# A change to a kernel

A Trainium2 kernel in raw Bass. Each change is traced through the code before it is run; then its result is given, and at the end why.

## The inputs

From the reference program:

~~~python
D_MODEL = 1024
BATCH = 1
SEQ = 512
DEPTH = 2
GLA_HEADS = 4
GLA_DK = 64
GLA_DV = 128
GLA_GATE_RANK = 16
GLA_GATE_TEMP = 16.0
GLA_CHUNK = 64
NSA_HEADS = 8
NSA_KV_GROUPS = 2
NSA_HPG = NSA_HEADS // NSA_KV_GROUPS
NSA_DH = 64
NSA_CMP_BLOCK = 32
NSA_CMP_STRIDE = 16
NSA_CMP_HIDDEN = 128
NSA_SEL_BLOCK = 64
NSA_TOPN = 16
NSA_WINDOW = 512
NSA_QBLOCK = 128
NSA_BRANCHES = 3
SGU_WIDTH = 2 * D_MODEL
SGU_GROUPS = 8
SGU_CHUNK = 128
FFN_HIDDEN = 4 * D_MODEL
NORM_EPS = 1e-6
NEG_BIG = -1e30
POS_BIG = 1e30
EVEN_PROJ_SIZES = (GLA_HEADS * GLA_DK, GLA_HEADS * GLA_DK, GLA_HEADS * GLA_DV, GLA_GATE_RANK, GLA_HEADS * GLA_DV, NSA_HEADS * NSA_DH, NSA_KV_GROUPS * NSA_DH, NSA_KV_GROUPS * NSA_DH, NSA_KV_GROUPS * NSA_DH, NSA_KV_GROUPS * NSA_DH, NSA_KV_GROUPS * NSA_DH, NSA_KV_GROUPS * NSA_DH, NSA_HEADS * NSA_BRANCHES)
EVEN_PROJ_WIDTH = sum(EVEN_PROJ_SIZES)
EVEN_MIX_WIDTH = GLA_HEADS * GLA_DV + NSA_HEADS * NSA_DH
DEPTH_2 = 1
GRID_W = 64
HEAD_DIM = 64
def setup_inputs(seed=0):
    out = dict(first_inputs(seed))
    for name, value in second_inputs(seed + 1).items():
        if name != "x":
            out[name + "_2"] = value
    return out
def setup_inputs(seed=0):
    import zlib
    import numpy as np
    out = dict(_drawn_inputs(seed))
    spreads = {}
    factors = {'nsa_gate_b': 4.689,
     'o_ln_g': 3.8,
     'o_ln_b': 22.564,
     'ln0_b_2': 2.8,
     'b_in_2': 8.0,
     'na_rpb_2': 42.814,
     'swa_sink_2': 64.0,
     'b_out_2': 3.355,
     'ln1_b_2': 2.782,
     'b_ff1_2': 6.871,
     'b_ff2_2': 3.332,
     'ln2_b_2': 2.795}
    for name, (base, spread) in spreads.items():
        noise = np.random.default_rng([zlib.crc32(name.encode()), seed]).standard_normal(out[name].shape)
        drawn = base * np.exp(spread * noise) if base else spread * noise
        out[name] = jnp.asarray(drawn.astype(out[name].dtype))
    for name, factor in factors.items():
        out[name] = (out[name] * factor).astype(out[name].dtype)
    return out
~~~

## The kernel

This version passes the check below. Parts that the changes do not touch are left out, as marked.

~~~python
from contextlib import ExitStack
import numpy as np
import concourse.bass as bass
from concourse import mybir
F32 = mybir.dt.float32
F32R = mybir.dt.float32r
BF16 = mybir.dt.bfloat16
ACT = mybir.ActivationFunctionType
ALU = mybir.AluOpType
AX = mybir.AxisListType
P = 128
T = 512
TB = T // P
D = 1024
KC = D // P
# ... lines 16 to 19 left out
HD = 64
GLA_CHUNK = 64
CMP_BLOCK, CMP_STRIDE, N_CMP = 32, 16, 31
# ... lines 23 to 26 left out
ALPHA = float(2.0 ** 0.25)
# ... lines 28 to 30 left out
BASE, NP = {}, 0
# ... lines 32 to 34 left out
VEC, NV = {}, 0
# ... lines 36 to 38 left out
    VEC[_name] = NV
# ... lines 40 to 45 left out
ITEM, NI = {}, 0
for _name, _n in [("gla", 4), ("nsa", 4), ("sgu", 16), ("ln0", 8), ("na", 4), ("swa", 4), ("mixed", 8), ("ln1", 8)]:
    ITEM[_name] = NI
    NI += _n
UNITS = []
# ... lines 51 to 68 left out
SPREAD = {name: i for i, name in enumerate(["pre0", "post0", "post1", "pre2", "post2", "post3", "mean0", "var0", "mean1",
# ... lines 70 to 88 left out
BESIDE = set(range(BASE["mix2_in"] + 12, BASE["mix2_branch"]))
BANK = [n % 2 if n in BESIDE else n % 4 for n in range(NP)]
BANKS = [{b} for b in BANK]
# ... lines 92 to 101 left out
def build(nc, stream, x, vec, con, rope, cmp_pos, cmp_w1, cmp_w2, gate_w, ln_gb, w_s, b_s, rpb, out, stop=None):
    with ExitStack() as ctx:
        sems = {}
        def sem(name):
            if name not in sems:
                sems[name] = ctx.enter_context(nc.semaphore(name))
            return sems[name]
        place = [16512]
        def keep(name, shape, dt=F32):
            size = int(np.prod(shape[1:])) * (2 if dt == BF16 else 4)
            size = -(-size // 32) * 32
            t = nc.alloc_sbuf_tensor_at(name, shape, dt, offset=place[0])
# ... lines 114 to 119 left out
        xf_at = place[0]
# ... lines 121 to 123 left out
        diag_at = place[0]
# ... lines 125 to 128 left out
        part = nc.alloc_sbuf_tensor_at("part", [P, T], F32, offset=misc_at)
        vecs = keep("vecs", [P, NV])
# ... lines 131 to 138 left out
        def at(name, shape, kb, dt=F32):
            assert shared + int(kb * 1024) + int(np.prod(shape[1:])) * 4 <= nc.sbuf_usable_end, name
            return nc.alloc_sbuf_tensor_at(name, shape, dt, offset=shared + int(kb * 1024))
# ... lines 142 to 157 left out
        n_k = [[at("n_k00", [P, T], 24), nc.alloc_sbuf_tensor_at("n_k01", [P, T], F32, offset=diag_at)],
# ... lines 159 to 161 left out
        c_bl = nc.alloc_sbuf_tensor_at("c_bl", [P, 2, CMP_STEP, 2 * 32], F32, offset=sq_at)
# ... lines 163 to 176 left out
        n_o = at("n_o", [P, TB, 8, HD], 56)
        v_tok = at("v_tok", [P, TB, 2 * D], 0)
        gb = at("gb", [P, 2, 2 * D], 32)
        u = at("u", [P, 2 * KC, T], 48)
        wst = at("wst", [P, 8, P], 80)
        bs = nc.alloc_sbuf_tensor_at("bs", [P, 8 * P], F32, offset=xf_at)
        ropes = at("ropes", [P, 2, T], 0)
        rtmp = at("rtmp", [P, 2, T], 4)
        rtmp2 = at("rtmp2", [P, 2, T], 8)
# ... lines 186 to 195 stand in the diff
        a_s = at("a_s", [P, 2, T], 76)
        w_o = at("w_o", [P, TB, 8, HD], 76)
        sig = at("sig", [P, 2 * KC, T], 32)
        ps = [ctx.enter_context(nc.psum_tensor(f"ps{i}", [P, T], F32)) for i in range(8)]
        ident = cons[:, CON["ident"]:CON["ident"] + P]
        ones = cons[:, CON["ones"]:CON["ones"] + P]
        def col(table, i=0):
            return vecs[:, VEC[table] + i:VEC[table] + i + 1]
        def con_col(name):
# ... lines 205 to 207 left out
        panel_done = sem("panel_done")
        taken = {"act": sem("act_taken"), "dve": sem("dve_taken")}
        setup = sem("setup")
        def act_split(act, n, more=0, panels_more=0):
# ... lines 212 to 215 left out
            if m >= RING:
                act.wait_ge(panel_done, m - RING + 1 + panels_more)
# ... lines 218 to 225 left out
        def pe_free(pe, n, more=0):
            for bank in sorted(BANKS[n]):
                before = [m for m in range(max(0, n - 8), n) if bank in BANKS[m]]
                if before:
                    r = panel_reader(before[-1])
                    pe.wait_ge(taken[r], READS[r][before[-1] + 1] + more)
        def pe_panel(pe, n, operand, ready=None, more=0, free_more=0, blocks=range(KC), bank=None, free=True,
# ... lines 233 to 236 left out
            bank = ps[BANK[n]] if bank is None else bank
            blocks = list(blocks)
            for i, k in enumerate(blocks):
# ... lines 240 to 245 left out
            if last:
                mm.then_inc(panel_done, 1)
        class Chain:
            def __init__(self, eng, name):
                self.eng, self.sem, self.n = eng, sem(name), 0
            def __call__(self, ins):
                self.n += 1
                ins.then_inc(self.sem, 1)
                self.eng.wait_ge(self.sem, self.n)
        def act_item(act, i, dst, src):
            act.wait_ge(sem("xf_ready"), i + 1)
            nc.scalar.activation(dst[:, 0], src, ACT.Copy).then_inc(sem("xhi_ready"), 1)
        def pool_item(pool, i, dst, src):
            pool.wait_ge(sem("xhi_ready"), i + 1)
            nc.gpsimd.tensor_tensor(dst[:, 1], src, dst[:, 0].bitcast(F32), ALU.subtract).then_inc(sem("xlo_ready"), 1)
        def xf_free(dve, i):
            if i >= 4:
                dve.wait_ge(sem("xlo_ready"), i - 3)
        def item_ready(name):
            return (sem("xlo_ready"), ITEM[name])
# ... lines 266 to 269 left out
        def act_squares(act, i, src, wait=None):
# ... lines 271 to 275 left out
        def act_sd(act, i, eps, src=None):
# ... lines 277 to 279 left out
            nc.scalar.activation(stat[:, SD, 0:TB], src, ACT.Sqrt, scale=1.0 / D, bias=con_col(eps))\
                .then_inc(sem("sd_ready"), 1)
        def pe_sum(pe, last):
            for i, src in enumerate((part, last)):
# ... lines 284 to 291 left out
        def pool_squares(pool, i):
            for k in range(1, KC - 1):
                pool.wait_ge(sem("sq_ready"), 8 * i + k + 1)
                pool.wait_ge(sem("sq_summed"), 8 * i + (k if k > 1 else 0))
                nc.gpsimd.tensor_tensor(part[:, :], sq[:, 0] if k == 1 else part[:, :], sq[:, k % 2], ALU.add)\
                    .then_inc(sem("sq_summed"), 2 if k == 1 else 1)
        def pool_chunks(pool, m, src, ready):
            for k in range(1, KC - 1):
# ... lines 300 to 302 left out
                nc.gpsimd.tensor_tensor(part[:, :], src[:, 0] if k == 1 else part[:, :], src[:, k], ALU.add)\
# ... lines 304 to 308 left out
        def dve_diag(dve, chain, src):
            for t in range(TB):
                ins = nc.vector.tensor_scalar(diag[:, t], ident, src[:, t:t + 1], None, ALU.mult)
            ins.then_inc(sem("diag_ready"), 1)
# ... lines 313 to 336 left out
        def dve_between(dve, g_post, r, q, g_pre):
            for k in range(KC + 1):
# ... lines 339 to 344 left out
                if k < KC:
                    dve.wait_ge(sem("post_ready"), 8 * r + k + 1)
                    nc.vector.tensor_tensor(h[:, k], h[:, k], acc[:, k], ALU.add).then_inc(sem("h_ready"), 1)
# ... lines 348 to 360 left out
        def pe_pair(pe, n, ready):
# ... lines 362 to 364 left out
            for k in range(KC):
                pe.wait_ge(ready[0], ready[1] + k + 1)
                for m in (n, n + 1):
                    for w, xx in ((0, 0), (0, 1), (1, 0)):
                        mm = nc.tensor.matmul(ps[BANK[m]][:, :], ring[:, m % RING, w, k * P:(k + 1) * P],
                                              xa[:, k, xx], start=(k == 0 and w == 0 and xx == 0),
                                              stop=(k == KC - 1 and w == 1))
                    if k == KC - 1:
                        mm.then_inc(panel_done, 1)
        def act_items(act, name, dst, src, n=KC, first=0):
            for k in range(n):
                act_item(act, ITEM[name] + k, dst[:, first + k], src(ITEM[name] + k))
        def pool_items(pool, name, dst, src, n=KC, first=0):
            for k in range(n):
                pool_item(pool, ITEM[name] + k, dst[:, first + k], src(ITEM[name] + k))
# ... lines 380 to 383 left out
        def mixed_ready(k):
            return taken["dve"], READS["dve"][BASE["mix2_out"]] + k + 1
# ... lines 386 to 392 left out
        def dve_ln(dve, chain, m, name, g, src=h):
# ... lines 394 to 400 left out
            for k in range(KC):
                i = (ITEM[name] if name else NI) + k
# ... lines 403 to 407 left out
                                               op0=ALU.mult, op1=ALU.mult).then_inc(sem("xf_ready"), 1)
        def act_ln_items(act, name, b):
            for k in range(KC):
                i = ITEM[name] + k
                act.wait_ge(sem("xf_ready"), i + 1)
                nc.scalar.activation(h[:, k], tile(i), ACT.Identity, bias=col(b, k)).then_inc(sem("ln_h"), 1)
                nc.scalar.activation(xa[:, k, 0], tile(i), ACT.Identity, bias=col(b, k))\
                    .then_inc(sem("xhi_ready"), 1)
        def ffn_out_ready(s):
            return lambda k: (taken["dve"], READS["dve"][BASE[s]] + 3 * KC + k + 1)
        def pe_ffn(pe, s, ready, norm=None):
# ... lines 419 to 427 left out
            def turn(g):
                for j in range(2 * KC):
                    n = base + j
                    if j < 4:
                        pe.wait_ge(taken["dve"], READS["dve"][base] + KC * (g - 1) + 4 + j + 1)
                    else:
                        r = panel_reader(n - 4)
                        pe.wait_ge(taken[r], READS[r][n - 3] + KC * g)
# ... lines 436 to 439 left out
        def act_ffn(act, s, bias=None, norm=None):
            base = BASE[s]
            u0 = sum(4 * KC for q in ("ffn0", "ffn1", "ffn2") if BASE[q] < base)
            def turn(g, splits=2 * KC):
                for j in range(2 * KC):
# ... lines 445 to 450 left out
                    if j < KC:
                        act.wait_ge(panel_done, base + j + 1 + 2 * KC * g)
                        b = 0.0 if bias is None else vecs[:, bass.ds(VEC[bias] + j + KC * g, 1)]
                        nc.scalar.activation(relu[:, j % 2], ps[(base + j) % 4][:, :], ACT.Relu, bias=b)\
                            .then_inc(taken["act"], 1)
                    if norm is not None and j > KC and g is last_turn:
                        square(j - KC - 1)
            def square(k):
                act.wait_ge(taken["dve"], READS["dve"][base] + 3 * KC + k + 1)
# ... lines 460 to 466 left out
        def dve_ffn(dve, s):
            base = BASE[s]
            u0 = sum(4 * KC for q in ("ffn0", "ffn1", "ffn2") if BASE[q] < base)
            def turn(g, splits=2 * KC):
                for j in range(2 * KC):
                    if j < splits:
                        dve_split(dve, base + j, more=2 * KC * g)
                    if j < KC:
                        dve.wait_ge(taken["act"], READS["act"][base] + j + 1 + KC * g)
# ... lines 476 to 479 left out
                                                ALU.subtract).then_inc(sem("ff_lo"), 1)
                    else:
                        dve.wait_ge(panel_done, base + j + 1 + 2 * KC * g)
                        dve.wait_ge(taken["dve"], READS["dve"][base] + (j - KC) + KC * g)
                        nc.vector.tensor_tensor(acc[:, j - KC], acc[:, j - KC], ps[(base + j) % 4][:, :], ALU.add)\
                            .then_inc(taken["dve"], 1)
            with dve.Fori(0, 4 - (s == "ffn2")) as g:
                turn(g)
            if s == "ffn2":
# ... lines 489 to 503 stand in the diff
            q, k, _ = operands(u_)
            if u_ >= 2:
                pe.wait_ge(sem("at_probs"), u_ - 1)
            masks = []
            if kind in ("sel", "win"):
                masks = [(t * P, lowb)]
            if kind == "swa":
                if t > 0:
                    masks.append((0, upb))
                if t < TB - 1:
                    masks.append((nk - P, lowb))
            bank = ps[4 + u_ % 2]
            mm = nc.tensor.matmul(bank[:, 0:nk], q, k, start=True, stop=not masks)
            for i, (c, m) in enumerate(masks):
                mm = nc.tensor.matmul(bank[:, c:c + P], identb[:, :], m[:, :], start=False, stop=i == len(masks) - 1)
            mm.then_inc(sem("at_scores"), 1)
        def pe_turn(pe, u_, probs):
            nk = UNITS[u_][5]
            pe.wait_ge(sem("at_probs"), u_ + 1)
            if u_ >= 2:
                pe.wait_ge(sem("at_turned"), u_ - 1)
            for j in range(nk // P):
                mm = nc.tensor.transpose(ps[6 + u_ % 2][:, j * P:(j + 1) * P], probs[:, u_ % 2, j * P:(j + 1) * P], ident)
            mm.then_inc(sem("at_turn"), 1)
        def pe_values(pe, u_, turned):
            nk = UNITS[u_][5]
# ... lines 530 to 533 left out
            for j in range(nk // P):
                mm = nc.tensor.matmul(ps[2][:, 0:HD], turned[:, u_ % 2, j * P:(j + 1) * P], v[j],
                                      start=(j == 0), stop=(j == nk // P - 1))
            mm.then_inc(sem("at_values"), 1)
        def pe_blocks(pe, first, blocks, operand):
            for b in blocks:
# ... lines 540 to 543 left out
                for w, xx in ((0, 0), (0, 1), (1, 0)):
                    mm = nc.tensor.matmul(ps[BANK[n]][:, :], ring[:, n % RING, w, k * P:(k + 1) * P],
                                          operand[:, k, xx], start=(k == 0 and w == 0 and xx == 0),
                                          stop=(k == KC - 1 and w == 1))
                if k == KC - 1:
                    mm.then_inc(panel_done, 1)
# ... lines 550 to 559 left out
        NMAX, SUM, SINK, DEN, REC, WGT = range(6)
        def act_attention(act, first, last, probs, turned, beside=None):
            for i in range(first, last + 2):
                if i < last:
                    kind, g, p, t, k0, nk, head = UNITS[i]
# ... lines 565 to 568 left out
                    src = a_s[:, i % 2, 0:nk] if kind == "na" else ps[4 + i % 2][:, 0:nk]
                    nc.scalar.activation(probs[:, i % 2, 0:nk], src, ACT.Exp, bias=stat[:, NMAX, s:s + 1],
                                         accum_out=stat[:, SUM, s:s + 1]).then_inc(sem("at_probs"), 1)
                    if kind == "swa":
                        nc.scalar.activation(stat[:, SINK, s:s + 1], col("sink", head), ACT.Exp,
                                             bias=stat[:, NMAX, s:s + 1]).then_inc(sem("at_sink"), 1)
                if first <= i - 1 < last:
                    nk = UNITS[i - 1][5]
# ... lines 577 to 579 left out
                    nc.scalar.activation(turned[:, (i - 1) % 2, 0:nk], ps[6 + (i - 1) % 2][:, 0:nk], ACT.Copy)\
# ... lines 581 to 583 left out
        def dve_attention(dve, chain, first, last, o, beside=None):
            for i in range(first, last + 2):
                if i < last:
                    kind, g, p, t, k0, nk, head = UNITS[i]
                    s = i % 4
                    dve.wait_ge(sem("at_scores"), i + 1)
                    src = ps[4 + i % 2][:, 0:nk]
                    if kind == "na":
                        dve.wait_ge(sem("rpb_masked"), head + 1)
                        if i >= 2:
                            dve.wait_ge(sem("at_probs"), i - 1)
                        c = (7 - 2 * t - 1) * NA_W
                        chain(nc.vector.tensor_tensor(a_s[:, i % 2], src, t2[:, head % 2, c:c + T], ALU.add))
# ... lines 597 to 606 left out
                if i - 2 >= first:
                    w = i - 2
                    kind, g, p, t, k0, nk, head = UNITS[w]
# ... lines 610 to 612 left out
                    if kind == "swa":
                        dve.wait_ge(sem("at_sink"), w - U_SWA + 1)
                        chain(nc.vector.tensor_tensor(stat[:, DEN, s:s + 1], den, stat[:, SINK, s:s + 1], ALU.add))
# ... lines 616 to 618 left out
                    dst = o[:, t, head]
                    if kind in ("sel", "win"):
                        gate = n_gate[:, t, 3 * head + (1 if kind == "sel" else 2):3 * head + (2 if kind == "sel" else 3)]
                        chain(nc.vector.tensor_tensor(stat[:, WGT, s:s + 1], stat[:, REC, s:s + 1], gate, ALU.mult))
                        if kind == "sel":
                            nc.vector.tensor_scalar(dst, res, stat[:, WGT, s:s + 1], None, ALU.mult)\
# ... lines 625 to 629 left out
                        nc.vector.scalar_tensor_tensor(out=dst, in0=res, scalar=stat[:, WGT, s:s + 1], in1=dst,
                                                       op0=ALU.mult, op1=ALU.add).then_inc(sem("at_out"), 1)
                    else:
                        nc.vector.tensor_scalar(dst, res, stat[:, REC, s:s + 1], None, ALU.mult)\
# ... lines 634 to 645 left out
        def dve_outs(dve, name, count, scale=None):
            for k in range(4):
# ... lines 648 to 651 left out
                if scale is None:
                    ins = nc.vector.tensor_copy(xf[:, i % 4], bank)
                else:
                    ins = nc.vector.scalar_tensor_tensor(out=xf[:, i % 4], in0=bank, scalar=scale(k)[0],
                                                         in1=scale(k)[1], op0=ALU.mult, op1=ALU.mult)
                ins.then_inc(sem("xf_ready"), 1)
                dve.wait_ge(sem("xf_ready"), i + 1)
# ... lines 659 to 662 left out
        def act_value(act, n, bias=0.0):
# ... lines 664 to 666 left out
            act.wait_ge(panel_done, n + 1)
            nc.scalar.activation(sq[:, v % 2], ps[BANK[n]][:, :], ACT.Identity, bias=bias).then_inc(taken["act"], 1)
        def value_bank(v):
            return ps[3] if v == 10 else ps[6 + v % 2]
        def pe_value(pe, n):
            v = VT[n]
            r = panel_reader(n)
            pe.wait_ge(taken[r], READS[r][n + 1])
# ... lines 675 to 679 left out
        def dve_value(dve, n, dst):
            v = VT[n]
            dve.wait_ge(sem("v_turn"), v + 1)
            nc.vector.tensor_copy(dst, value_bank(v)[:, :].rearrange("p (t d) -> p t d", t=TB))\
# ... lines 684 to 687 left out
        def _(sp):
            sp.dma_start(cons[:, :], con).then_inc(setup, 16)
            sp.dma_start(vecs[:, :], vec).then_inc(setup, 16)
# ... lines 691 to 711 left out
        def _(pool):
# ... lines 713 to 722 left out
            for i in range(2):
                for g in range(2):
                    if i or g:
                        pool.wait_ge(sem("keys_zero"), 2 * i + g)
                    r = slice(HD * (1 - g), HD * (1 - g) + HD)
                    pool.memset(n_k[i][g][r, :], 0.0).then_inc(sem("keys_zero"), 1)
            pool.wait_ge(sem("gla_scores_out"), 8)
            pool.wait_ge(sem("keys_zero"), 4)
# ... lines 731 to 735 left out
            pool.wait_ge(sem("xf_ready"), ITEM["gla"] + 4)
# ... lines 737 to 762 left out
            for t in range(TB):
# ... lines 764 to 767 left out
                nc.gpsimd.tensor_tensor(v_tok[:, t], v_tok[:, t], gb[:, 1], ALU.add).then_inc(sem("v_normed"), 1)
            for k in range(2 * KC):
                i = ITEM["sgu"] + k
                if k == KC:
                    pool.wait_ge(panel_done, BASE["sgu_out"] + KC)
# ... lines 773 to 776 left out
            pool.memset(acc[:, :, :], 0.0).then_inc(sem("acc_zero"), 1)
            pool_squares(pool, 7)
            pool_chunks(pool, 0, h, residual_ready)
            pool.wait_ge(panel_done, BASE["ffn1"] + 64)
            pool.dma_start(ropes[:, :, :], rope).then_inc(sem("rope_in"), 16)
            def load_rpb(hd):
                pool.dma_start(t2[:, hd % 2], rpb[hd]).then_inc(sem(f"rpb_in{hd % 2}"), 16)
            load_rpb(0)
            load_rpb(1)
            pool_squares(pool, 8)
# ... lines 787 to 792 stand in the diff
                m = cons[:, CON["nacol"]:CON["nacol"] + NA_W].unsqueeze(1).to_broadcast([P, 14, NA_W])
                nc.gpsimd.tensor_tensor(v, v, m, ALU.add).then_inc(sem("rpb_masked"), 1)
                if hd >= 1 and hd + 1 < 8:
                    pool.wait_ge(sem("at_max"), U_NA + 4 * hd)
                    load_rpb(hd + 1)
            pool_items(pool, "na", xb, tile, 4)
            pool_items(pool, "swa", xb, tile, 4, 4)
            for c in range(KC):
                i = ITEM["mixed"] + c
# ... lines 802 to 804 left out
            for k in range(KC):
                i = ITEM["ln1"] + k
# ... lines 807 to 810 left out
        def _(pe):
# ... lines 812 to 814 left out
            def gla_gate_logits():
                pe.wait_ge(sem("gate_w_in"), 16)
                pe.wait_ge(taken["dve"], 1)
# ... lines 818 to 825 left out
            def gla_score():
                pe.wait_ge(sem("gla_ke"), 4)
                pe.wait_ge(sem("v_done"), 4)
                for hd in range(4):
                    p, r = hd // 2, slice(HD * (hd % 2), HD * (hd % 2) + HD)
                    pe.wait_ge(sem("gla_kt"), p + 1)
                    for t in range(TB):
                        s = slice(t * P, (t + 1) * P)
# ... lines 834 to 844 left out
            def gla_output(t):
# ... lines 846 to 848 left out
                for odd in range(2):
# ... lines 850 to 852 left out
                    for p in range(2):
                        hd = 2 * p + odd
                        r = slice(HD * odd, HD * odd + HD)
                        dst = bank[:, p * P:(p + 1) * P]
                        mm = nc.tensor.matmul(dst, g_at[:, hd, t], g_v[:, t, hd * P:(hd + 1) * P], start=True,
# ... lines 858 to 894 left out
            def gla_out_block(b):
                n, k = BASE["mix0_gla"] + b // KC, b % KC
                if k == 0:
                    pe_free(pe, n)
                    pe.wait_ge(lo_done, n + 1)
                    if b == 0:
                        pe.wait_ge(sem("xlo_ready"), ITEM["gla"] + 4)
# ... lines 902 to 905 left out
                if k == KC - 1:
                    mm.then_inc(panel_done, 1)
# ... lines 908 to 975 left out
            pe.wait_ge(taken["dve"], READS["dve"][M0 + 23])
# ... lines 977 to 979 left out
            for j in range(4):
# ... lines 981 to 983 left out
                for k in range(KC):
                    if j == 0 and k < 4:
                        pe.wait_ge(sem("xlo_ready"), ITEM["nsa"] + k + 1)
# ... lines 987 to 990 left out
                mm.then_inc(panel_done, 1)
# ... lines 992 to 1019 left out
            with pe.Fori(1, 4) as g:
                for j in range(RING):
                    pe.wait_ge(taken["dve"], READS["dve"][B] + j + 1 + RING * (g - 1))
# ... lines 1023 to 1025 left out
            pe.wait_ge(taken["dve"], READS["dve"][B + 16])
# ... lines 1027 to 1036 left out
            for half in range(2):
                for k in range(KC):
                    pe_panel(pe, BASE["sgu_out"] + KC * half + k, xa,
                             (sem("xlo_ready"), ITEM["sgu"] + KC * half) if k == 0 else None)
# ... lines 1041 to 1056 left out
            def beside_na(i):
                if i < NA_UNITS:
                    pe_blocks(pe, M2 + 12, [b for b in blocks_beside(i, 6, NA_UNITS) if b >= 2], xa)
                for c in range(6):
                    if NA_END[c] + 1 != i:
                        continue
                    if c == 5:
                        pe.wait_ge(sem("rope_out"), 5)
                        pe_value(pe, M2 + 17)
                        continue
                    pe.wait_ge(taken["act"], READS["act"][M2 + 13 + c])
                    if c >= 1:
                        pe.wait_ge(sem("rope_out"), c)
# ... lines 1070 to 1098 left out
        def _(act):
# ... lines 1100 to 1108 left out
            def copy_out(n, dst, func=ACT.Copy, **kw):
                act.wait_ge(panel_done, n + 1)
                return nc.scalar.activation(dst, ps[BANK[n]][:, :], func, **kw).then_inc(taken["act"], 1)
# ... lines 1112 to 1115 left out
            def gla_logs():
                for p in range(2):
                    chain(nc.scalar.activation(g_t[:, p], g_t[:, p], ACT.Exp, scale=-1.0))
                for p in range(2):
                    nc.scalar.activation(g_t[:, p], g_t[:, p], ACT.Ln, bias=con_col("one")).then_inc(sem("gla_ln"), 1)
# ... lines 1121 to 1133 left out
            def gla_scores_out(hd):
                act.wait_ge(sem("gla_scores"), hd + 1)
                for odd in range(2):
                    r = slice(HD * odd, HD * odd + HD)
# ... lines 1138 to 1140 left out
            def gla_out(t):
                for odd in range(2):
                    bank = ps[(6 if t % 2 else 4) + odd]
                    act.wait_ge(sem("gla_out"), 2 * t + odd + 1)
                    dst = g_o[:, t].rearrange("p (q o d) -> p q o d", q=2, o=2)[:, :, odd]
                    nc.scalar.activation(dst, bank[:, 0:256].rearrange("p (q d) -> p q d", q=2), ACT.Copy)\
                        .then_inc(sem("gla_out_taken"), 1)
            for i in range(23):
                n = M0 + i
                act_split(act, n)
                if i == 0:
                    act.wait_ge(taken["dve"], 1)
                    nc.scalar.activation(misc[32:64, :], misc[32:64, :], ACT.Sigmoid,
                                         bias=vecs[32:64, VEC["nsa_gate_b"]:VEC["nsa_gate_b"] + 1])\
                        .then_inc(sem("gates_ready"), 1)
                if 9 <= i < 13:
                    act.wait_ge(taken["dve"], READS["dve"][n + 1])
# ... lines 1158 to 1174 left out
                if i == 19:
                    act.wait_ge(sem("gla_ssq"), TB)
                    nc.scalar.activation(stat[:, 1, 0:16], stat[:, 0, 0:16], ACT.Sqrt, scale=1.0 / P,
                                         bias=con_col("eps6")).then_inc(sem("gla_sd"), 1)
            act_items(act, "gla", xb, tile, 4)
            def beside_nsa(i):
                for j in range(4):
# ... lines 1182 to 1184 left out
                    if BLOCK_AT[KC * j + KC - 1] == i:
                        act.wait_ge(panel_done, n + 1)
                        nc.scalar.activation(acc[:, 2 * j], ps[0][:, :], ACT.Copy)
                        nc.scalar.activation(acc[:, 2 * j + 1], ps[1][:, :], ACT.Copy).then_inc(taken["act"], 1)
# ... lines 1189 to 1202 left out
            def act_squares_pair(j):
                act.wait_ge(taken["dve"], READS["dve"][BASE["mix0_nsa"] + j + 1])
# ... lines 1205 to 1220 left out
            for i in range(2 * KC):
                act_split(act, B + i)
                act.wait_ge(taken["dve"], READS["dve"][B + i + 1])
# ... lines 1224 to 1226 left out
            for i in range(2 * KC):
                n = B + 2 * KC + i
                act_split(act, n)
                act.wait_ge(taken["dve"], READS["dve"][n + 1])
                nc.scalar.activation(u[:, i], u[:, i], ACT.Gelu_apprx_tanh).then_inc(sem("u_gelu"), 1)
                if i == 5:
                    act.wait_ge(sem("vn_var"), TB)
                    nc.scalar.activation(stat[:, 1, 0:TB], stat[:, 0, 0:2 * TB:2], ACT.Sqrt, bias=con_col("eps6"))\
                        .then_inc(sem("vn_sd"), 1)
            B = BASE["sgu_out"]
            for k in range(KC):
                act_item(act, ITEM["sgu"] + k, xa[:, k], u[:, k])
            for k in range(KC):
                act_split(act, B + k)
                copy_out(B + k, acc[:, k])
            for k in range(KC):
                act_item(act, ITEM["sgu"] + KC + k, xa[:, k], u[:, KC + k])
            for k in range(KC):
                act_split(act, B + KC + k)
                if k >= 1:
                    act.wait_ge(taken["dve"], READS["dve"][B + KC] + k)
                    act_square(act, 5, k - 1, acc[:, k - 1])
            act.wait_ge(taken["dve"], READS["dve"][B + KC] + KC)
# ... lines 1250 to 1253 left out
            act_ffn(act, "ffn1", norm=7)
            act.wait_ge(sem("corrected"), 2)
            act_sd(act, 7, "eps6", stat[:, MEANSQ, 0:TB])
            act_ln(act, 0)
            act_ln_items(act, "ln0", "ln0_b")
            for i in range(12):
                n = M2 + i
                act_split(act, n)
                b = col("b_in", i)
# ... lines 1263 to 1269 stand in the diff
                if i < NA_UNITS:
                    for b in blocks_beside(i, count, NA_UNITS):
                        if b % KC == 0:
                            act_split(act, first + b // KC)
                        if b % KC == KC - 1:
                            take(b // KC)
            def take_swa(c):
                b = col("b_in", 12 + c)
                if c == 5:
                    act_value(act, M2 + 17, b)
                    return
                if c >= 2:
                    act.wait_ge(sem("rope_out"), c - 1)
                copy_out(M2 + 12 + c, rtmp[:, c % 2], ACT.Identity, bias=b)
            def take_gate(j):
                copy_out(BASE["mix2_gate"] + j, sig[:, j], ACT.Sigmoid, bias=col("b_in", 18 + KC * (j % 2) + j // 2))
# ... lines 1286 to 1295 left out
            for c in range(KC):
                act_split(act, BASE["mix2_branch"] + c)
                act_item(act, ITEM["mixed"] + c, xa[:, c], tile(ITEM["mixed"] + c))
# ... lines 1299 to 1304 left out
            for k in range(KC):
                i = NI + k
                act.wait_ge(sem("xf_ready"), i + 1)
                nc.scalar.activation(h[:, k], tile(i), ACT.Identity, bias=col("ln2_b", k)).then_inc(sem("y_ready"), 1)
        @block.vector
        def _(dve):
            chain = Chain(dve, "dve_chain")
            dve.wait_ge(setup, 32)
            for dst, name in ((identb, "ident"), (lowb, "low"), (upb, "up")):
                nc.vector.tensor_copy(dst[:, :], cons[:, CON[name]:CON[name] + P])
            nc.vector.tensor_scalar(stat[:, 8, 4:12], vecs[:, VEC["sink"]:VEC["sink"] + 8], -1.0, None, ALU.mult)
            chain(nc.vector.tensor_scalar(bqa[:, :], vecs[:, VEC["b_in"]:VEC["b_in"] + 4], HD ** -0.5, None,
# ... lines 1317 to 1325 left out
            def gla_decay(p):
# ... lines 1327 to 1330 left out
                nc.vector.tensor_tensor_scan(g_b[:, p], cons[:, CON["scan"]:CON["scan"] + T], g_t[:, p], 0.0,
                                             ALU.mult, ALU.add).then_inc(sem("gla_cum"), 1)
# ... lines 1333 to 1337 left out
            def gla_scale(p):
                dve.wait_ge(sem("gla_exp"), p + 1)
                dve.wait_ge(taken["dve"], 5)
# ... lines 1341 to 1345 left out
            def gla_step(c):
# ... lines 1347 to 1352 left out
                for p in range(2):
                    for odd in range(2):
                        r = slice(HD * odd, HD * odd + HD)
                        src = ps[4 + c % 2][r, (2 * p + odd) * P:(2 * p + odd + 1) * P]
                        if c == 0:
                            ins = nc.vector.tensor_copy(g_s[r, 1, p], src)
                        else:
                            ins = nc.vector.scalar_tensor_tensor(out=g_s[r, c + 1, p], in0=g_s[r, c, p],
                                                                 scalar=stat[r, 2 + p, c:c + 1], in1=src,
                                                                 op0=ALU.mult, op1=ALU.add)
                ins.then_inc(sem("gla_state"), 1)
            def gla_squares(t):
                dve.wait_ge(sem("gla_out_taken"), 2 * t + 2)
                chain(nc.vector.tensor_tensor(xf[:, t % 2], g_o[:, t], g_o[:, t], ALU.mult))
                nc.vector.tensor_reduce(stat[:, 0, 4 * t:4 * t + 4], xf[:, t % 2].rearrange("p (h d) -> p h d", h=4),
                                        AX.X, ALU.add).then_inc(sem("gla_ssq"), 1)
# ... lines 1369 to 1372 left out
            def take(i):
                n = M0 + i
                dve.wait_ge(panel_done, n + 1)
                if n in VT:
# ... lines 1377 to 1379 left out
                    dst = sq[:, v % 2]
                elif i == 0:
                    dst = misc[:, :]
                elif i < 5:
                    dst = g_q[:, i - 1] if i < 3 else g_k[:, i - 3]
                elif i < 13:
                    dst = g_r[:, i - 9]
                elif i < 19:
                    dst = n_q[:, i - 13] if i < 17 else n_c[:, i - 17]
                else:
                    for g in range(2):
                        if g == 0 and i == 19:
                            dve.wait_ge(sem("keys_zero"), 4)
                        r = slice(HD * g, HD * g + HD)
                        ins = nc.vector.tensor_tensor(n_k[(i - 19) // 2][g][r, :], ps[BANK[n]][r, :], rs[r, :],
                                                      ALU.mult)
                    ins.then_inc(taken["dve"], 1)
                    return
                if i in (1, 2, 13, 14, 15, 16):
                    ins = nc.vector.scalar_tensor_tensor(out=dst, in0=ps[BANK[n]][:, :], scalar=HD ** -0.5,
                                                         in1=rs[:, :], op0=ALU.mult, op1=ALU.mult)
                else:
                    ins = nc.vector.tensor_tensor(dst, ps[BANK[n]][:, :], rs[:, :], ALU.mult)
                ins.then_inc(taken["dve"], 1)
            for i in range(23):
# ... lines 1405 to 1422 left out
                if i == 19:
                    dve.wait_ge(sem("gates_turned"), 1)
                    for t in range(TB):
                        ins = nc.vector.tensor_copy(n_gate[:, t], ps[4][:, t * P + 32:t * P + 56])
# ... lines 1427 to 1437 left out
            def cmp_blocks(q):
                if q == 0:
                    dve.wait_ge(sem("cmp_zero"), 2)
                    dve.wait_ge(sem("cmp_in"), 32)
                    dve.wait_ge(taken["dve"], READS["dve"][M0 + 23])
# ... lines 1443 to 1447 left out
                for g in range(2):
                    r = slice(HD * g, HD * g + HD)
                    ins = nc.vector.tensor_tensor(c_bl[r, q % 2, :, 32 * g:32 * g + N_CMP],
# ... lines 1451 to 1453 left out
                ins.then_inc(sem("cmp_blocks"), 1)
# ... lines 1455 to 1458 left out
            def cmp_kv_copy():
                dve.wait_ge(sem("cmp_kv"), 1)
                nc.vector.tensor_copy(c_kc[:, :], ps[3][:, 0:32])
                for j in range(4):
                    r = slice(32 * j, 32 * j + 32)
                    ins = nc.vector.tensor_copy(c_vbd[r, :, j], ps[3][r, P:2 * P].rearrange("p (g d) -> p g d", g=2))
                ins.then_inc(sem("cmp_kv_ready"), 1)
            def cmp_centre(g):
                dve.wait_ge(sem("cmp_scores"), g + 1)
                for t in range(TB):
                    neg = cons[:, CON["cmpneg"] + 32 * t:CON["cmpneg"] + 32 * t + 32].unsqueeze(1)
                    ins = nc.vector.tensor_tensor(c_s[:, g, t], ps[3][:, t * P:(t + 1) * P]
# ... lines 1471 to 1477 left out
            def cmp_normalise(g):
                dve.wait_ge(sem("cmp_exp"), g + 1)
                for t in range(TB):
                    one = cons[:, CON["cmpone"] + 32 * t:CON["cmpone"] + 32 * t + 32].unsqueeze(1)
                    ins = nc.vector.tensor_tensor(c_e[:, g, t], c_e[:, g, t], one.to_broadcast([P, 4, 32]), ALU.mult)
# ... lines 1483 to 1485 left out
                chain(nc.vector.tensor_reduce(den, flat, AX.X, ALU.add))
# ... lines 1487 to 1490 left out
            def cmp_add(t):
# ... lines 1492 to 1499 left out
                nc.vector.tensor_tensor(n_o[:, t], n_o[:, t], c_x[:, :, :], ALU.add).then_inc(sem("cmp_added"), 1)
# ... lines 1501 to 1521 left out
            for j in range(4):
                n = BASE["mix0_nsa"] + j
                dve_split(dve, n)
                dve.wait_ge(panel_done, n + 1)
                for k in (2 * j, 2 * j + 1):
                    ins = nc.vector.tensor_tensor(acc[:, k], acc[:, k], ps[2 * (j % 2) + k % 2][:, :], ALU.add)
                ins.then_inc(taken["dve"], 1)
# ... lines 1529 to 1544 left out
            def take(n, dst):
                dve.wait_ge(panel_done, n + 1)
                nc.vector.tensor_tensor(dst, ps[BANK[n]][:, :], rs[:, :], ALU.mult).then_inc(taken["dve"], 1)
# ... lines 1548 to 1557 left out
            for i in range(2 * KC):
# ... lines 1559 to 1564 left out
                if i < TB:
                    for j in range(4):
                        ins = nc.vector.bn_stats(bn[:, i, j], v_tok[:, i, j * T:(j + 1) * T])
                    chain(ins)
# ... lines 1569 to 1582 left out
            for k in range(2 * KC):
                bank = ps[k % 4] if k < KC else ps[4 + k % 4]
                dve.wait_ge(sem("mixed_v"), k + 1)
                bias = bs[:, (k // 2) * P:(k // 2 + 1) * P].unsqueeze(1).to_broadcast([P, TB, P])
                nc.vector.tensor_tensor(sq[:, k % 2].rearrange("p (t i) -> p t i", t=TB),
                                        bank[:, :].rearrange("p (t i) -> p t i", t=TB), bias, ALU.add)\
                    .then_inc(sem("y_taken"), 1)
                dve.wait_ge(sem("y_taken"), k + 1)
                nc.vector.tensor_tensor(u[:, k], u[:, k], sq[:, k % 2], ALU.mult).then_inc(sem("xf_ready"), 1)
# ... lines 1592 to 1594 left out
            for k in range(KC):
                dve_split(dve, B + KC + k)
                dve.wait_ge(panel_done, B + KC + k + 1)
                dve.wait_ge(taken["act"], READS["act"][B] + k + 1)
                nc.vector.tensor_tensor(acc[:, k], acc[:, k], ps[(B + KC + k) % 4][:, :], ALU.add)\
                    .then_inc(taken["dve"], 1)
# ... lines 1601 to 1603 left out
            dve.wait_ge(sem("acc_zero"), 2)
            dve_ffn(dve, "ffn1")
            dve_rms_ffn(dve, chain, 7, "post3")
            dve_between(dve, 7, 3, None, None)
            dve_ln(dve, chain, 0, "ln0", "ln0_g")
            def rope_out(c):
                dve.wait_ge(sem("rope_turn"), c + 1)
                s = HD ** -0.5 if c < 4 else 1.0
                nc.vector.scalar_tensor_tensor(out=rtmp2[:, 0], in0=rtmp[:, c % 2], scalar=s, in1=ropes[:, 0],
# ... lines 1613 to 1620 stand in the diff
                dve_split(dve, n)
                if n - 1 in VT:
                    dve_value(dve, n - 1, a_v[:, :, (i - 9) * P:(i - 8) * P])
            dve_value(dve, M2 + 11, a_v[:, :, 3 * P:4 * P])
            def beside(i, first, count):
                if i < NA_UNITS:
                    for b in blocks_beside(i, count, NA_UNITS):
                        if b % KC == 0:
                            dve_split(dve, first + b // KC)
            def beside_na(i):
                beside(i, M2 + 12, 6)
                for c in range(6):
# ... lines 1633 to 1636 left out
                    if c < 5:
                        rope_out(c)
# ... lines 1639 to 1648 left out
            for k in range(KC):
                nc.vector.tensor_scalar(h[:, k], h[:, k], ALPHA, col("b_out", k), ALU.mult, ALU.add)\
                    .then_inc(sem("h_scaled"), 1)
            for c in range(KC):
                n = BASE["mix2_branch"] + c
                i = ITEM["mixed"] + c
                dve_split(dve, n)
                dve.wait_ge(panel_done, n + 1)
                dve.wait_ge(taken["act"], READS["act"][n])
                xf_free(dve, i)
                nc.vector.tensor_tensor(sig[:, 2 * c], sig[:, 2 * c], ps[BANK[n]][:, :], ALU.mult)\
                    .then_inc(taken["dve"], 1)
                chain(nc.vector.tensor_tensor(sig[:, 2 * c + 1], sig[:, 2 * c + 1], ps[6 + c % 2][:, :], ALU.mult))
                nc.vector.tensor_tensor(xf[:, i % 4], sig[:, 2 * c], sig[:, 2 * c + 1], ALU.add)\
                    .then_inc(sem("xf_ready"), 1)
# ... lines 1664 to 1666 left out
            for k in range(KC):
                dve_split(dve, B + k)
                dve.wait_ge(panel_done, B + k + 1)
                nc.vector.tensor_tensor(h[:, k], h[:, k], ps[(B + k) % 4][:, :], ALU.add).then_inc(taken["dve"], 1)
            dve_ln(dve, chain, 1, "ln1", "ln1_g")
            for k in range(KC):
                dve.wait_ge(sem("ln_h"), KC + k + 1)
                ins = nc.vector.tensor_scalar(acc[:, k], h[:, k], ALPHA, col("b_ff2", k), ALU.mult, ALU.add)
            chain(ins)
            dve_ffn(dve, "ffn2")
            dve_ln(dve, chain, 2, None, "ln2_g", acc)
def packed(inputs):
# ... lines 1679 to 1711 left out
    b_in = f["b_in_2"][0]
    parts = [f["norm_g"], f["gla_b_gate"], f["gla_norm"], None, f["ln0_g_2"], f["ln0_b_2"], f["ln1_g_2"],
             f["ln1_b_2"], f["ln2_g_2"], f["ln2_b_2"], np.concatenate([b_in[two], b_in[2304:]]), f["b_out_2"],
# ... lines 1715 to 1773 left out
~~~

## The check

Each version is built for the chip and then run in the instruction-level simulator with its race detector on. The run must end, and the outputs must be finite and agree with the reference within bounds. A version can fail by a data race, a semaphore race, a deadlock, NaN or inf, wrong values, a read of memory that it has not written, or a refusal by the build. The simulator fills memory that was never written with NaN and refuses most reads of bytes that still belong to an earlier tile.

## Change 1, to the kernel above

~~~diff
--- before.py
+++ after.py
@@ -186,10 +186,10 @@
         t2 = at("t2", [P, 2, 14 * NA_W], 16)
         a_o = at("a_o", [P, TB, 8, HD], 24)
         a_q = at("a_q", [P, 4, T], 32)
-        a_k = at("a_k", [P, 4, T], 40)
+        a_k = [at("a_k0", [P, 4, T], 40), nc.alloc_sbuf_tensor_at("a_k1", [P, 4, T], F32, offset=xf_at)]
         a_v = at("a_v", [P, TB, T], 48)
         w_q = at("w_q", [P, 4, T], 56)
-        w_k = at("w_k", [P, 1, T], 64)
+        w_k = [at("w_k0", [P, T], 64), nc.alloc_sbuf_tensor_at("w_k1", [P, T], F32, offset=diag_at)]
         w_v = at("w_v", [P, TB, P], 66)
         a_p = at("a_p", [P, 2, T], 68)
         a_pt = at("a_pt", [P, 2, T], 72)
@@ -489,15 +489,14 @@
                 turn(3, 2 * KC - AHEAD)
         def operands(u_):
             kind, g, p, t, k0, nk, head = UNITS[u_]
-            r = slice(HD * g, HD * g + HD)
             if kind in ("sel", "win"):
                 i = int(kind == "win")
                 return (n_q[:, p, t * P:(t + 1) * P], n_k[i][g][:, k0:k0 + nk],
                         [n_v[:, i, j, HD * g:HD * g + HD] for j in range(nk // P)])
             if kind == "na":
-                return (a_q[r, p, t * P:(t + 1) * P], a_k[r, p, k0:k0 + nk],
+                return (a_q[:, p, t * P:(t + 1) * P], a_k[g][:, p, k0:k0 + nk],
                         [a_v[:, j, HD * head:HD * head + HD] for j in range(nk // P)])
-            return (w_q[r, p, t * P:(t + 1) * P], w_k[r, 0, k0:k0 + nk],
+            return (w_q[:, p, t * P:(t + 1) * P], w_k[g][:, k0:k0 + nk],
                     [w_v[:, k0 // P + j, HD * g:HD * g + HD] for j in range(nk // P)])
         def pe_scores(pe, u_):
             kind, g, p, t, k0, nk, head = UNITS[u_]
@@ -787,6 +786,13 @@
             for k in range(KC):
                 i = ITEM["ln0"] + k
                 pool_item(pool, i, xa[:, k], h[:, k])
+            pool.wait_ge(sem("xlo_ready"), ITEM["ln0"] + KC)
+            for i, keys in enumerate((a_k, w_k)):
+                for g in range(2):
+                    pool.wait_ge(sem("keys_zero"), 4 + 2 * i + g)
+                    r = slice(HD * (1 - g), HD * (1 - g) + HD)
+                    pool.memset(keys[g][r], 0.0).then_inc(sem("keys_zero"), 1)
+            pool.wait_ge(sem("keys_zero"), 8)
             for hd in range(8):
                 pool.wait_ge(sem(f"rpb_in{hd % 2}"), 16 * (hd // 2 + 1))
                 v = t2[:, hd % 2].rearrange("p (s c) -> p s c", c=NA_W)
@@ -1263,7 +1269,14 @@
                 if i < 4:
                     copy_out(n, a_q[:, i], ACT.Identity, bias=bqa[:, i:i + 1], scale=HD ** -0.5)
                 elif i < 8:
-                    copy_out(n, a_k[:, i - 4], ACT.Identity, bias=b)
+                    act.wait_ge(panel_done, n + 1)
+                    if i == 4:
+                        act.wait_ge(sem("keys_zero"), 8)
+                    for g in range(2):
+                        r = slice(HD * g, HD * g + HD)
+                        ins = nc.scalar.activation(a_k[g][r, i - 4], ps[BANK[n]][r, :], ACT.Identity,
+                                                   bias=vecs[r, VEC["b_in"] + i:VEC["b_in"] + i + 1])
+                    ins.then_inc(taken["act"], 1)
                 else:
                     act_value(act, n, b)
             def beside(i, first, count, take):
@@ -1613,8 +1626,13 @@
                                                op0=ALU.mult, op1=ALU.mult)
                 chain(nc.vector.scalar_tensor_tensor(out=rtmp2[:, 1], in0=ps[3][:, :], scalar=s,
                                                      in1=ropes[:, 1], op0=ALU.mult, op1=ALU.mult))
-                dst = w_q[:, c] if c < 4 else w_k[:, 0]
-                nc.vector.tensor_tensor(dst, rtmp2[:, 0], rtmp2[:, 1], ALU.add).then_inc(sem("rope_out"), 1)
+                if c < 4:
+                    ins = nc.vector.tensor_tensor(w_q[:, c], rtmp2[:, 0], rtmp2[:, 1], ALU.add)
+                else:
+                    for g in range(2):
+                        r = slice(HD * g, HD * g + HD)
+                        ins = nc.vector.tensor_tensor(w_k[g][r, :], rtmp2[r, 0], rtmp2[r, 1], ALU.add)
+                ins.then_inc(sem("rope_out"), 1)
                 dve.wait_ge(sem("rope_out"), c + 1)
             for i in range(12):
                 n = M2 + i
~~~

### Trace

1. The hunks, in order.
 - Allocation: `a_k` becomes a pair, `a_k0` at shared+40 KiB and `a_k1` at `xf_at`. `w_k` becomes a pair, `w_k0` at shared+64 KiB and `w_k1` at `diag_at`.
 - `operands`: the `na` and `swa` scores drop the 64-row slice `r`, take all 128 rows of `a_q`/`w_q`, and pick the keys by `g`.
 - Pool: a wait on `xlo_ready`, four half-height memsets, `keys_zero` carried from 4 to 8.
 - ACT: panels M2+4 to M2+7 are evacuated by two half-height activations, with one increment of `taken["act"]`, and a wait on `keys_zero` at 8.
 - DVE `rope_out`: at `c == 4` two half-height adds into `w_k[g]`, with one increment of `rope_out`.

2. Sizes. `a_k1` is 4 x 512 x 4 = 8192 bytes per partition. The code indexes `xf[:, i % 4]` with 512-column fp32 tiles, so four slots are 8192 bytes too. `w_k1` is 2048 bytes; `n_k01`, also `[P, T]` F32, already sits at `diag_at`, and `diag[:, t]` holds TB blocks of P columns, 4 x 128 x 4 = 2048. `a_k0` covers 40 to 48 KiB and `w_k0` 64 to 66 KiB, the ranges the old tensors had, so `w_v` at 66 is untouched. The `at` assert is met by larger offsets such as `a_s` at 76.

3. Is the arithmetic of the scores the same? For `g = 0`, `a_k[0]` has data on rows 0 to 63 and is zeroed on `HD * (1 - g)` = 64 to 127. For `g = 1` it is the reverse. `a_q[:, p]` is written on all rows by `copy_out(n, a_q[:, i], ...)`. A full 128-row contraction adds the other head's finite query times zero. `w_q[:, c]` is also written whole for c = 0..3, and `w_k[g]` is masked the same way. Indices agree: old `a_k[r, p, ...]` is now `a_k[g][:, p, ...]`, and old `w_k[r, 0, ...]` is `w_k[g][:, ...]`. The result is unchanged. Both matmul operands now start at partition 0 and the dtype stays F32.

4. Are all bytes written before the PE reads them? `a_k[g]` has its zero half from Pool for all four p, and its data half from ACT for `i - 4` = 0..3. `w_k[g]` has its zero half from Pool and its data half from DVE at c = 4. No column is missed: `keys[g][r]` spans the whole free extent and `rtmp2[r, 0]` is 512 wide.

5. `keys_zero` counts. The earlier loop waits 1, 2, 3 before its later memsets and ends at 4, with `pool.wait_ge(sem("keys_zero"), 4)`. The new loop waits 4, 5, 6, 7 for (i,g) = (0,0), (0,1), (1,0), (1,1) and ends at 8. All increments come from Pool and each waits for the one before, so no wait can be met by a mixed set. DVE's wait for 4 at i = 19 lies before the ln0 stage, and it is a greater-or-equal wait.

6. Does ACT's wait for 8 close a cycle? Pool needs `xlo_ready` at `ITEM["ln0"] + KC`: the list gives ln0 = 4+4+16+4... which must be read in order: gla 0, nsa 4, sgu 8, ln0 24, so the value is 32. Pool's own eight `pool_item` calls bring it there, and each needs `xhi_ready` from `act_ln_items`, which precedes the M2 loop on ACT. Pool then needs nothing more to finish the memsets. The rpb waits come after them. ACT at i = 4 is therefore released; the PE, held by bank reuse, waits on ACT only.

7. Is `xf` free when `a_k1[0:64]` is zeroed? The ln0 tiles are written by DVE (`xf_ready`) and read by ACT twice per item, the second read raising `xhi_ready`. Pool's item waits on `xhi_ready` i+1, so at `xlo_ready` 32 both reads of every tile are over; the Trainium skill's PSUM page calls the ScalarE queue strict FIFO, so the `ln_h` read precedes its `xhi_ready` partner. Pool's own source for ln0 is `h`, not `xf`. ACT's later write of rows 64 to 127 follows its own reads and the wait for 8. `bs` shares `xf_at` but belongs to the SGU, finished before ln0.

8. Is `diag` free when `w_k1` is zeroed? `dve_diag` feeds PE broadcasts during the norm; `dve_ln` produces the `xf` tiles from them, raising `xf_ready`. The middle of `dve_ln` is left out, but a scaled tile cannot exist before its statistic has been broadcast. Pool's wait stands behind all eight tiles, so PE's reads of `diag` are behind it.

9. Do later writers of `xf` and `diag` meet live keys? `dve_outs` with `xf[:, i % 4]` next writes `xf` for item `na`. It consumes transposed attention outputs; DVE's `dve_attention` has by then waited `at_scores` for every NA unit, so PE's reads of `a_k1` are over. Pool's and ACT's writes are behind those scores by `keys_zero` and `taken["act"]`. The exact place of the call is left out. `w_k1` must live through SWA; the next printed norm is `dve_ln(dve, chain, 1, "ln1", ...)`, after the branch and output panels, well past the SWA scores. `sig` starts at 32 KiB with 16 slots of 2 KiB, ending at 64: `w_k0` lies past it, and `a_k0` has the same overlap with `sig` as the old tensor, ACT having waited for Pool's zeros.

10. The earlier memset of `a_k0` and `w_k0` moves their first write forward, to before panel M2+4. Prior users printed there are `gb` (32 to 48) and `u` (48 to 80), both SGU, ended before ffn1. PE's operand for M2 is `xa`, read all through NA beside the old `a_k`, so it cannot lie there. FFN buffers are not fully printed, but the ln0 result depends on ffn1 having completed.

11. ACT's split evacuation. `ps[BANK[n]][r, :]` to `a_k[g][r, i - 4]` starts at partition 0 or 64 on both sides, and the bias is `vecs[r, VEC["b_in"] + i : ...]`, the same column `col` returns. Panel wait is kept. One increment on the second activation keeps the `taken["act"]` count at one per panel; in FIFO order the first half is done too. The bank is not released early.

12. `rope_out`. Both rtmp2 halves are produced through `chain`, which waits each time on DVE. The two adds read SBUF inputs that start in the same quadrant (0, then 64), so the Vector page's hang condition is not met. The increment stays one per c, and `dve.wait_ge(sem("rope_out"), c + 1)` follows. Is the zero half ordered before PE's SWA scores? Pool to ACT by `keys_zero` 8, ACT to PE by `taken["act"]` of the later panels such as M2+13.

13. Legality: Pool memsets SBUF only; partition halves of 64 already appear in the earlier loop. `keys[g][r]` with one slice leaves the remaining dimensions whole, as partial indexing does elsewhere.

14. No fault was found. The riskiest access is Pool's memset and ACT's write over `xf`; it is closed by `pool.wait_ge(sem("xlo_ready"), ITEM["ln0"] + KC)` and `act.wait_ge(sem("keys_zero"), 8)`. The remaining doubt is in unprinted uses of `xf` or `diag` between ln0 and the end of attention. The forecast is a pass.

Verdict before the run: it passes the check (chance of passing: 86 in 100).

### Result

The version passed the check.

## Why change 1 passed

A near version failed with a data race:

~~~text
RaceCondition: Single-core race (core 0)
READ(w_k1_121) without proper synchronization with prior op WRITE(xb_67) which is Activation instruction #821, but this READ is only synchronized with Activation instructions through #817.
Prior Instruction I-11104 : ACT Activation wait:S[xf_ready]>=36 out=[dt.float32r@xb_67_set+3072:[[8192, 128], [1, 512]]] in=[dt.float32@xf_53_set+1536:[[2048, 128], [1, 512]], 0, 1, 0] func=ActivationFunctionType.Copy  update:S[xhi_ready]++1
[cut]
~~~

From that version to this one:

~~~diff
--- before.py
+++ after.py
@@ -190,5 +190,5 @@
         a_v = at("a_v", [P, TB, T], 48)
         w_q = at("w_q", [P, 4, T], 56)
-        w_k = [at("w_k0", [P, T], 64), at("w_k1", [P, T], 12)]
+        w_k = [at("w_k0", [P, T], 64), nc.alloc_sbuf_tensor_at("w_k1", [P, T], F32, offset=diag_at)]
         w_v = at("w_v", [P, TB, P], 66)
         a_p = at("a_p", [P, 2, T], 68)
~~~

The easiest place to break is the lifetime of `w_k[1]`. `rope_out(4)` writes it beside NA, and the PE reads it in the SWA scores through `w_k[g][:, k0:k0 + nk]`. In between, the NA outputs become items: `act_items` writes `xb[:, k, 0]` with `ACT.Copy`.

In the near version, `at("w_k1", [P, T], 12)` occupied 12 to 14 KiB of the shared area. The message's `xb_67_set+3072` is element 3 x 1024, 12288 bytes into `xb`, which is `xb[:, 3, 0]`. Its wait `xf_ready`>=36 means item 35, the last NA item (`ITEM["na"]` is 32). The READ was synchronized only through Activation #817, not #821. The base of `xb` is left out; an `xb` at shared + 0 KiB fits, likely.

The present line, `offset=diag_at`, moves those 2048 bytes out of `xb`. `diag` serves the norms: ln0 is over once `xlo_ready` reaches 32, where Pool zeroes the rows, and the next printed norm is `dve_ln(dve, chain, 1, "ln1", "ln1_g")`, after SWA. `a_k1` on `xf` can end sooner, because NA scores finish before `dve_outs` refills `xf`.

The deciding rule, from the code's lifetimes and the message: storage for keys must have no other writer between the key write and the last score.

On a chip. No chip run of this version is shown, and a pass in the simulator leaves that open.

The trace in hindsight. The forecast was right. Step 9 decided it: `w_k1` "must live through SWA", and the next printed norm comes after that.

Step 6 is false in "ln0 = 4+4+16+4...": the sum before ln0 is 4+4+16 = 24; its 32 for `ITEM["ln0"] + KC` is right. Step 12 is false in "Both rtmp2 halves are produced through `chain`": `rtmp2[:, 0]` is a plain `nc.vector.scalar_tensor_tensor`, and only `rtmp2[:, 1]` is inside `chain`.

Steps 8 and 9 rested on the unprinted middle of `dve_ln` and place of `dve_outs`; step 10 left open the FFN buffers that are not fully printed. In the simulator the pass settles the doubt about unprinted uses of `xf` and `diag`. Step 14 ranked `xf` riskiest, while the near version broke at `w_k1`.

To carry over. When a longer-lived key buffer is laid over existing storage, list every writer of that storage from the key's write to its last score read, including output staging between two attention stages.
